# A change to a kernel

A Trainium2 kernel in raw Bass. Each change is traced through the code before it is run; then its result is given, and at the end why.

## The inputs

From the reference program:

~~~python
D_MODEL = 1024
BATCH = 1
SEQ = 512
DEPTH = 1
DEC_BATCH = 8
DEC_SEQ = 4
PAST_LEN = 256
PAGE_SIZE = 128
D_RNN = D_MODEL
RNN_BLOCKS = 16
RNN_BLOCK_W = D_RNN // RNN_BLOCKS
CONV_W = 4
LRU_C = 8.0
N_HEADS = 8
HEAD_DIM = 64
ATT_W = N_HEADS * HEAD_DIM
IDX_HEADS = 8
IDX_DIM = 64
TOPK_MAX = 256
QBLOCK = 128
N_BUCKETS = 32
MAX_DISTANCE = 128
D_FF = ((-(-8 * D_MODEL // 3) + 255) // 256) * 256
P_DIM = 256
EPS = 1e-6
IN_WIDTHS = (D_RNN, D_RNN, ATT_W, ATT_W, ATT_W, IDX_HEADS * IDX_DIM, IDX_DIM, IDX_HEADS, D_MODEL, D_MODEL)
D_IN = sum(IN_WIDTHS)
kernel_name = 'hybrid_rglru_dsa_decoder_step'
~~~

The reference program's inputs, by name, type and shape:

~~~text
x_prompt: float32 [1, 512, 1024]
x_sample: float32 [8, 4, 1024]
p_prompt: float32 [1, 1, 512, 256]
p_sample: float32 [1, 8, 4, 256]
cache_k: float32 [1, 20, 128, 8, 64]
cache_v: float32 [1, 20, 128, 8, 64]
cache_idx_k: float32 [1, 20, 128, 64]
state_rglru_h: float32 [1, 8, 1024]
state_conv: float32 [1, 8, 3, 1024]
page_table: int32 [8, 2]
rel_bias: float32 [32, 8]
norm_mix: float32 [1, 1024]
w_in: float32 [1, 1024, 6216]
conv_w: float32 [1, 4, 1024]
conv_b: float32 [1, 1024]
w_rg_a: float32 [1, 16, 64, 64]
b_rg_a: float32 [1, 1024]
w_rg_x: float32 [1, 16, 64, 64]
b_rg_x: float32 [1, 1024]
lru_lambda: float32 [1, 1024]
w_rnn_out: float32 [1, 1024, 1024]
w_att_out: float32 [1, 512, 1024]
w_o: float32 [1, 1024, 1024]
norm_ffn: float32 [1, 1024]
w_ffn_gate: float32 [1, 1024, 2816]
w_ffn_up: float32 [1, 1024, 2816]
w_ffn_down: float32 [1, 2816, 1024]
norm_ple: float32 [1, 1024]
w_ple_gate: float32 [1, 1024, 1024]
w_ple_proj: float32 [1, 256, 1024]
norm_final: float32 [1024]
~~~

## The kernel

This version passes the check below. Parts that the changes do not touch are left out, as marked.

~~~python
from contextlib import ExitStack
import numpy as np
import concourse.bass as bass
from concourse import mybir
F32 = mybir.dt.float32
F32R = mybir.dt.float32r
I32 = mybir.dt.int32
ALU = mybir.AluOpType
ACT = mybir.ActivationFunctionType
P = 128
D = 1024
DC = D // P
SEQ = 512
NB = 8
NJ = 4
NS = NB * NJ
T = SEQ + NS
HT = T // 2
TT = SEQ // P
NH = 8
HD = 64
ATT = NH * HD
HP = NH // 2
PG = 128
NPG = 2
PAST = NPG * PG
# ... lines 27 to 34 left out
LW = 640
# ... lines 36 to 41 left out
RING = 4
# ... lines 43 to 52 left out
NR = 44
# ... lines 54 to 57 left out
    def w_in(kind, j, cols=P):
        return (kind, j, [("w_in", 0, DC, W_AT[kind] + P * j, cols, "h", 0)])
    def square(kind, j, weight, operand, chunks=DC):
        return (kind, j, [(weight, 0, chunks, P * j, P, operand, 0)])
    tiles = [w_in("iq", j) for j in range(HP)] + [w_in("ik", 0, HD + NH)]
    for kind in ("q", "k", "v"):
        tiles += [w_in(kind, j) for j in range(HP)]
    tiles.append(w_in("xr", 0))
    for c in range(DC):
        tiles += [w_in("xr", c + 1)] * (c + 1 < DC) + [w_in("gr", c)]
# ... lines 68 to 72 left out
    tiles += [square("pp", j, "w_ple_proj", "p", PD // P) for j in range(DC)]
    for f0, fn in FFN_HALVES:
        for f in range(f0, f0 + fn):
            tiles += [square("gate", f, "w_ffn_gate", "h"), square("up", f, "w_ffn_up", "h")]
# ... lines 77 to 82 left out
TILES = plan_tiles()
UNITS = [(t, k, u) for t, (_, _, us) in enumerate(TILES) for k, u in enumerate(us)]
FIRST = {}
# ... lines 86 to 92 left out
    NTH[(_k, _j, _k == "down" and _u[0][1] >= FA)] = _t
LAST_UNIT = {t: n for n, (t, _, _) in enumerate(UNITS)}
# ... lines 95 to 107 stand in the diff
            jobs += ["spt", "spn"]
    for s in range(STEPS):
        jobs.append(("qk", s))
        if s == 3:
            jobs += ["st_a", "st_b"]
# ... lines 113 to 126 left out
def hybrid_decoder_step(nc, a, o):
# ... lines 128 to 130 left out
    def place(name, shape, dt=F32, over=None, plus=0):
        size = 4 * int(np.prod(shape[1:]))
        if over is None:
            spot[name] = free[0]
            free[0] += (size + 31) // 32 * 32
        else:
            spot[name] = spot[over] + plus
        assert spot[name] + size <= 229344, (name, spot[name] + size - 229344)
        return nc.alloc_sbuf_tensor_at(name, shape, dt, offset=spot[name])
# ... lines 140 to 142 left out
    h_hi = place("h_hi", [P, DC, T], F32R)
    h_lo = place("h_lo", [P, DC, T], F32R)
# ... lines 145 to 148 left out
    kT = place("kT", [P, HP, T])
# ... lines 150 to 158 left out
    prmT = place("prmT", [P, DC, NR])
# ... lines 160 to 162 left out
    stat = place("stat", [P, 64])
    sstat = place("sstat", [P, 8])
    top8 = place("top8", [P, 8])
# ... lines 166 to 171 stand in the diff
    idxp = place("idxp", [P, NB * NPG, 2, HD], F32, "act_lo")
    iks = place("iks", [P, NB, PAST], F32, "act_lo", 8192)
    prm = place("prm", [NR, D], F32, "act_lo", 17408)
# ... lines 175 to 186 left out
    vT = place("vT", [P, HP, T], F32, "x")
    ktok = [place(f"ktok{i}", [P, ATT], F32, "act_lo", 2048 * i) for i in range(2)]
    kpg = [place(f"kpg{i}", [P, NPG, ATT], F32, "act_hi", 17408 + 4096 * i) for i in range(2)]
    kts = [place(f"kts{i}", [P, HP, PAST], F32, "act_lo", 17920 + 4096 * i) for i in range(2)]
# ... lines 191 to 215 left out
    pp = place("pp", [P, DC, T], F32, "qT")
    sqacc = place("sqacc", [P, T], F32, "iqT")
    sqt = [place(f"sqt{i}", [P, T], F32, "iqT", 2176 * (1 + i)) for i in range(2)]
    rb = place("rb", [P, T], F32, "iqT", 2176 * 3)
    ytok = place("ytok", [P, TT + 1, D], F32, "h_hi")
    psD = nc.alloc_psum_tensor("psD", [P, 4, 512], F32)
    psX = [nc.alloc_psum_tensor(f"psX{i}", [P, 512], F32)[:] for i in range(4)]
    lines_d = nc.dram_tensor("bias_lines", [NH, P, LW], F32, kind="Internal").ap()
    x_d = nc.dram_tensor("x_saved", [P, DC * T], F32, kind="Internal").ap()
    ctx = ExitStack()
    with ctx:
# ... lines 227 to 230 left out
        w_loaded = sems("w_loaded", RING)
# ... lines 232 to 237 left out
        ik_dup, lines_saved, x_saved = sem("ik_dup"), sem("lines_saved"), sem("x_kept")
# ... lines 239 to 241 left out
        sq_done, rstd_v, rstd_a, diag_ok = sem("sq_done"), sem("rstd_v"), sem("rstd_a"), sem("diag_ok")
        n_t, n_hi, n_lo_v, n_lo_p = sem("n_t"), sem("n_hi"), sem("n_lo_v"), sem("n_lo_p")
        xn_ok, sq_ok, sqacc_ok, rb_v, rb_a = sem("xn_ok"), sem("sq_ok"), sem("sqacc_ok"), sem("rb_v"), sem("rb_a")
# ... lines 245 to 265 left out
        def bank(job):
            return psX[AUX[job] % 2]
        def got_tile(eng, t):
            eng.wait_ge(w_used, LAST_UNIT[t] + 1)
        def got_job(eng, job):
            eng.wait_ge(aux_done, AUX[job] + 1)
        def read_job(ins, job):
            return ins.then_inc(aux_read[AUX[job] % 2], 1)
        def read_tile(ins, t):
            return ins.then_inc(tile_read[t % 2], 1)
        def job_read(eng, job):
            n = AUX[job]
            eng.wait_ge(aux_read[n % 2], n // 2 + 1)
        def tile_is_read(eng, kind, j, last=False):
            t = NTH[(kind, j, last)]
            eng.wait_ge(tile_read[t % 2], t // 2 + 1)
        def all_read(eng, kind, n):
            tile_is_read(eng, kind, n - 2)
            tile_is_read(eng, kind, n - 1)
# ... lines 285 to 291 left out
        U = {k: FIRST[(k, 0)] for k in ("iq", "ik", "q", "k", "v", "xr", "ga", "gb", "wo", "pp", "pg")}
# ... lines 293 to 295 left out
        def _(sp):
            def load(n):
                if n >= len(UNITS):
                    return
                _, _, (w, r0, rc, c0, cc, _, _) = UNITS[n]
                if n >= RING:
                    sp.wait_ge(w_lo, n - RING + 1)
                src = a[w][0, P * r0:P * (r0 + rc), c0:c0 + cc].rearrange("(c p) n -> p c n", p=P)
                sp.dma_start(wraw[:, n % RING, 0:rc, 0:cc], src).then_inc(w_loaded[n % RING], 16)
            def pages(dst, pool, b, got):
                for g in range(NPG):
                    page = sp.value_load(pt[0:1, NPG * b + g:NPG * b + g + 1], min_val=0, max_val=n_pool - 1)
                    src = a[pool][0, bass.ds(page, 1)].rearrange("o s h d -> (o s) (h d)")
                    sp.dma_start(dst[:, g, :], src).then_inc(got, 16)
# ... lines 310 to 312 left out
            for row, name in ((R_MIX, "norm_mix"), (R_FFN, "norm_ffn"), (R_PLE, "norm_ple"), (R_CB, "conv_b"),
                              (R_BA, "b_rg_a"), (R_BX, "b_rg_x"), (R_LAM, "lru_lambda")):
                sp.dma_start(prm[row:row + 1, :], a[name]).then_inc(prm_in, 16)
            sp.dma_start(prm[R_FIN:R_FIN + 1, :], a["norm_final"].rearrange("(o d) -> o d", o=1)).then_inc(prm_in, 16)
            sp.dma_start(prm[R_CW:R_CW + CW, :], a["conv_w"][0]).then_inc(prm_in, 16)
            sp.dma_start(prm[R_SC:R_SH, :], a["state_conv"][0].rearrange("b i d -> (b i) d")).then_inc(prm_in, 16)
            sp.dma_start(prm[R_SH:NR, :], a["state_rglru_h"][0]).then_inc(prm_in, 16)
# ... lines 320 to 325 left out
            for b in range(NB):
                for g in range(NPG):
                    page = sp.value_load(pt[0:1, NPG * b + g:NPG * b + g + 1], min_val=0, max_val=n_pool - 1)
                    src = a["cache_idx_k"][0, bass.ds(page, 1)].rearrange("o s d -> (o s) d")
                    for r in range(2):
                        sp.dma_start(idxp[:, NPG * b + g, r, :], src).then_inc(idxp_in, 16)
            job_read(sp, ("x", DC - 2))
            job_read(sp, ("x", DC - 1))
            sp.dma_start(x_d, x[:].rearrange("p c t -> p (c t)")).then_inc(x_saved, 16)
            job_read(sp, "lines_a")
            job_read(sp, "lines_b")
            sp.dma_start(lines_d, lines[:].unsqueeze(1).broadcast_to([NH, P, LW])).then_inc(lines_saved, 16)
            for n in range(RING, 8):
                load(n)
            tile_is_read(sp, "ik", 0)
            sp.dma_start(ik2[HD:P, :], ikw[0:HD, :]).then_inc(ik_dup, 16)
            load(8)
            job_read(sp, "ik")
# ... lines 344 to 367 left out
            for t in range(TT + 1):
                load(17 + t)
                rows = P if t < TT else NS
                job_read(sp, ("kout", t))
                dst = (o["k_prompt"][0, 0, P * t:P * (t + 1)].rearrange("s h d -> s (h d)") if t < TT
                       else o["k_sample"][0].rearrange("b j h d -> (b j) (h d)"))
                sp.dma_start(dst, ktok[t % 2][0:rows, :]).then_inc(ktok_out[t % 2], 16)
# ... lines 375 to 382 stand in the diff
            for t in range(TT + 1):
                job_read(sp, ("vout", t))
                dst = (o["v_prompt"][0, 0, P * t:P * (t + 1)].rearrange("s h d -> s (h d)") if t < TT
                       else o["v_sample"][0].rearrange("b j h d -> (b j) (h d)"))
                sp.dma_start(dst, vtok[:, t, :] if t < TT else vtok_s[:]).then_inc(out_done, 16)
# ... lines 388 to 397 left out
            for h in range(NH):
                if h >= 2:
                    sp.wait_ge(tm_ok, TT * (h - 1))
                src = bass.AP(tensor=lines_d.tensor, offset=LW * P * h + P - 1, ap=[[LW - 1, P], [1, SEQ]])
                sp.dma_start(th[h % 2][:], src).then_inc(th_in[h % 2], 16)
# ... lines 403 to 428 left out
            for t in range(TT + 1):
# ... lines 430 to 432 left out
                dst = (o["y_prompt"][0, P * t:P * (t + 1), :] if t < TT
                       else o["y_sample"].rearrange("b j d -> (b j) d"))
                sp.dma_start(dst, ytok[0:rows, t, :]).then_inc(out_done, 16)
# ... lines 436 to 438 left out
            sp.wait_ge(x_saved, 16)
        @block.scalar
        def _(act):
# ... lines 442 to 447 left out
            def round_weights(n):
                if n >= len(UNITS):
                    return
                _, _, (_, _, rc, _, cc, _, _) = UNITS[n]
                act.wait_ge(w_loaded[n % RING], 16 * (n // RING + 1))
                if n >= RING:
                    act.wait_ge(w_used, n - RING + 1)
                sc.copy(whi[:, n % RING, 0:rc, 0:cc], wraw[:, n % RING, 0:rc, 0:cc]).then_inc(w_hi, 1)
            def norm_hi(k, c):
# ... lines 457 to 463 stand in the diff
                rows = P if t < TT else NS
                act.wait_ge(x_in[t], 16)
# ... lines 466 to 468 left out
                    act.wait_ge(pool_const, 1)
                sc.activation(junk[0:rows, :], xtok[0:rows, t, :], ACT.Square,
# ... lines 471 to 495 stand in the diff
                act.wait_ge(diag_ok, 2)
# ... lines 497 to 502 stand in the diff
            read_tile(sc.copy(two(ik2[0:HD, :]), acc(t)[0:HD]), t)
            round_weights(n + RING)
            n += 1
            def index_relu(s):
                got_job(act, ("idx", s))
# ... lines 508 to 512 left out
            def key_rows(t):
                rows = P if t < TT else NS
                got_job(act, ("kout", t))
                if t >= 2:
                    act.wait_ge(ktok_out[t % 2], 16 * (t // 2))
                else:
                    job_read(act, ("iks", 3))
                    job_read(act, ("iks", 2))
                read_job(sc.copy(ktok[t % 2][0:rows, :], bank(("kout", t))[0:rows, :]), ("kout", t))
            def value_rows(t):
                rows = P if t < TT else NS
                got_job(act, ("vout", t))
                dst = vtok[:, t, :] if t < TT else vtok_s[:]
                read_job(sc.copy(dst, bank(("vout", t))[0:rows, :]), ("vout", t))
            def past_keys(b):
                for g in range(NPG):
                    got_job(act, ("kts", b, g))
                    if b >= 2 and g == 0:
                        act.wait_ge(slogit_b, b - 1)
                    dst = kts[b % 2][:, :, PG * g:PG * (g + 1)]
                    src = bank(("kts", b, g))[:].rearrange("p (m s) -> p m s", s=PG)
                    read_job(sc.copy(dst, src), ("kts", b, g))
            for kind, dst, scale in (("q", qT, HD ** -0.5), ("k", kT, 1.0), ("v", vT, 1.0)):
                for t in tiles_of(kind):
                    j = TILES[t][1]
# ... lines 538 to 559 stand in the diff
                sc.activation(ps_s[:, g, :], ps_s[:, g, :], ACT.Exp, bias=sstat[:, g:g + 1], scale=-1.0,
                              accum_out=sstat[:, 2 + g:3 + g]).then_inc(sexp_ok, 1)
            def sample_turned():
                got_job(act, "spt")
                read_job(sc.copy(pts[:].rearrange("p a g q -> p (a g q)"), bank("spt")), "spt")
                got_job(act, "spn")
                read_job(sc.copy(ptn[:].rearrange("p g q -> p (g q)"), bank("spn")[0:NS, 0:2 * P]), "spn")
            def sample_out_hi():
                act.wait_ge(spv_b, NB)
                for h in range(2):
                    src = psX[2][HD * h:HD * (h + 1), 0:HP * 64].rearrange("p (m b h j) -> p m b h j", m=HP, b=NB, h=2)
                    for m in range(HP):
                        sc.copy(act_hi[HD * h:HD * (h + 1), 8 + m, SEQ:T].rearrange("p (b j) -> p b j", j=NJ),
                                src[:, m, :, h, :]).then_inc(so_hi, 1)
            def conv_line(c, t):
# ... lines 575 to 582 left out
                sc.copy(seqs(xe[s][:, S0:EXT])[:, :, 0:CW - 1],
                        prmT[:, c, R_SC:R_SH].rearrange("p (b i) -> p b i", b=NB)).then_inc(xe_ok, 1)
                sc.copy(xe[s][:, CW - 1:CW - 1 + HT], ps[:, 0, :]).then_inc(xe_ok, 1)
                sc.copy(xe[s][:, CW - 1 + HT:S0], ps[:, 1, 0:SEQ - HT]).then_inc(xe_ok, 1)
# ... lines 587 to 589 left out
                tile_is_read(act, "xr", c)
                if c >= 2:
                    act.wait_ge(u_ok, c - 1)
                sc.activation(xc[s][:], xe[s][:, 0:EO], ACT.Identity, scale=prmT[:, c, R_CW:R_CW + 1],
                              bias=prmT[:, c, R_CB:R_CB + 1]).then_inc(tap0, 1)
# ... lines 595 to 620 left out
            def y_upper(c):
                act.wait_ge(yt_ok, c + 1)
                sc.copy(act_hi[:, c, :], hmul[c % 2][:]).then_inc(y_hi, 1)
# ... lines 624 to 646 left out
            def attend_exp(s):
                w = P * (s % TT + 1)
                job_read(act, ("qk", s))
                sc.activation(pr[s % 3][:, 0:w], pr[s % 3][:, 0:w], ACT.Exp, bias=stat[:, 24 + s % 2:25 + s % 2],
                              scale=-1.0, accum_out=stat[:, 26 + s % 2:27 + s % 2]).then_inc(exp_ok, 1)
# ... lines 652 to 660 left out
            def attend_out_hi(m):
                act.wait_ge(pv_done, 2 * TT * (m + 1))
                sc.copy(act_hi[:, 8 + m, 0:SEQ], psX[3][:]).then_inc(o_hi, 1)
# ... lines 664 to 692 left out
            def upper(dst, k, hi_ok, scale=1.0):
                sc.activation(dst, hmul[k % 2][:], ACT.Copy, scale=scale).then_inc(hi_ok, 1)
            for j in range(DC):
# ... lines 696 to 704 left out
                if j >= 1 and j - 1 <= TT:
                    t = j - 1
                    c0, c1 = (P * t, P * (t + 1)) if t < TT else (SEQ, T)
# ... lines 708 to 718 left out
                sc.activation(sqt[i % 2][:], x[:, c, :], ACT.Square).then_inc(sq_ok, 1)
            for j in range(DC):
# ... lines 721 to 735 stand in the diff
                for f in range(fn):
# ... lines 737 to 756 left out
            act.wait_ge(rb_v, 2)
# ... lines 758 to 760 left out
            for j in range(DC):
# ... lines 762 to 768 left out
                if j >= 1:
                    square(2, j - 1)
                    sc.activation(pp[:, j - 1, :], x[:, j - 1, :], ACT.Copy,
                                  scale=prmT[:, j - 1, R_FIN:R_FIN + 1]).then_inc(xf_ok, 1)
            square(2, DC - 1)
            sc.activation(pp[:, DC - 1, :], x[:, DC - 1, :], ACT.Copy,
                          scale=prmT[:, DC - 1, R_FIN:R_FIN + 1]).then_inc(xf_ok, 1)
# ... lines 776 to 785 left out
        def _(dve):
# ... lines 787 to 792 left out
            def inverse_mean(ap, src):
# ... lines 794 to 843 stand in the diff
                w = LW // 2
                read_job(v.tensor_copy(lines[:, w * k:w * (k + 1)], bank(job)[0:NH, 0:w]), job)
            got_job(dve, "selT")
            read_job(v.tensor_copy(selT[:].rearrange("p g c -> p (g c)"), bank("selT")[:, 0:2 * NS]), "selT")
# ... lines 848 to 861 left out
            v.tensor_scalar(lru[:, 5, :], prmT[:, :, R_BX], 0.5, None, ALU.mult).then_inc(lru_v, 1)
            got_job(dve, "ik")
            kw = HD + NH
            src = bank("ik")[:, 0:(TT + 1) * kw].rearrange("p (t c) -> p t c", c=kw)
# ... lines 866 to 885 left out
            for g in range(2):
                src = bank("iwcol")[:, NH * g:NH * (g + 1)].unsqueeze(1).broadcast_to([P, NB // 2, NH])
# ... lines 888 to 918 left out
            dve.wait_ge(slogit_b, NB)
            dve.wait_ge(bias_in, 16 * 2 * NB // 2 * NJ)
# ... lines 921 to 936 left out
            def sample_out_lo():
                dve.wait_ge(so_hi, 2 * HP)
                for h in range(2):
                    rows = slice(HD * h, HD * (h + 1))
                    src = psX[2][rows, 0:HP * 64].rearrange("p (m b h j) -> p m b h j", m=HP, b=NB, h=2)
# ... lines 942 to 1052 left out
            for j in range(DC):
# ... lines 1054 to 1068 left out
                if j >= 1 and j - 1 <= TT:
                    tt = j - 1
                    c0, c1 = (P * tt, P * (tt + 1)) if tt < TT else (SEQ, T)
                    dve.wait_ge(p_hi_ok, tt + 1)
# ... lines 1073 to 1085 left out
            def row_factor(jobs):
# ... lines 1087 to 1091 left out
                v.reciprocal(rb[:], rb[:]).then_inc(rb_v, 1)
# ... lines 1093 to 1101 left out
            dve.wait_ge(rb_a, 1)
            norm(1, R_FFN, rb[:])
            k = 0
            for half, (f0, fn) in enumerate(FFN_HALVES):
                t0 = FIRST_TILE["gate"] + half * (2 * FA + DC)
                for f in range(fn):
                    t = t0 + 2 * f + 1
                    tile_is_read(dve, "gate", k)
# ... lines 1110 to 1113 left out
                    elif k == 1:
                        dve.wait_ge(n_lo_p, 8)
# ... lines 1116 to 1128 left out
            dve.wait_ge(rb_a, 2)
            norm(2, R_PLE, rb[:])
            for j in range(DC):
# ... lines 1132 to 1134 left out
                tile_is_read(dve, "pp", j)
                if j == 1:
                    dve.wait_ge(n_lo_p, 12)
# ... lines 1138 to 1152 left out
            inverse_mean(stat[:, 40:40 + TT + 1], stat[:, 40:40 + TT + 1]).then_inc(fs_v, 1)
# ... lines 1154 to 1161 left out
        def _(pool):
            g_ = nc.gpsimd
# ... lines 1164 to 1168 left out
            def lower_weights(n):
                if n >= len(UNITS):
                    return
                _, _, (_, _, rc, _, cc, _, _) = UNITS[n]
                s = n % RING
                pool.wait_ge(w_hi, n + 1)
                g_.tensor_tensor(wlo[:, s, 0:rc, 0:cc], wraw[:, s, 0:rc, 0:cc], whi[:, s, 0:rc, 0:cc].bitcast(F32),
# ... lines 1176 to 1182 stand in the diff
                if c == 0:
                    pool.wait_ge(ktok_out[0], 16 * 3)
                    pool.wait_ge(ktok_out[1], 16 * 2)
                if c == 5:
                    pool.wait_ge(spv_b, NB)
# ... lines 1188 to 1192 left out
            def own_new_keys(ap, fill):
# ... lines 1194 to 1196 left out
                return g_.affine_select(out=v, in_=v, compare_op=ALU.is_ge, fill=fill, base=NJ - 1,
                                        pattern=[[NJ, NB], [0, NJ]], channel_multiplier=-1)
            link(g_.memset(ident[:], 0.0))
            g_.affine_select(out=ident[:], in_=ident[:], compare_op=ALU.not_equal, fill=1.0, base=0,
                             pattern=[[-1, P]], channel_multiplier=1).then_inc(ident_ok, 1)
            g_.memset(stat[:], 1.0).then_inc(pool_const, 1)
# ... lines 1203 to 1213 stand in the diff
            v = sel[:].rearrange("p g (b h j) -> p (g b) h j", b=NB // 2, h=NH)
            link(g_.affine_select(out=v, in_=v, compare_op=ALU.not_equal, fill=1.0, base=0,
                                  pattern=[[-NJ, NB], [0, NH], [-1, NJ]], channel_multiplier=1))
            link(g_.memset(hm[:], 1.0))
            link(g_.affine_select(out=hm[:], in_=hm[:], compare_op=ALU.is_ge, fill=0.0, base=0,
                                  pattern=[[-NS, NB // 2], [-NJ, NH]], channel_multiplier=1))
# ... lines 1220 to 1226 stand in the diff
                    for h in range(2):
                        rows = slice(HD * h, HD * (h + 1))
                        dst = iqbd[rows].rearrange("p b (m h j) -> p b m h j", h=2, j=NJ)[:, :, :, h, :]
                        src = iqT[rows, :, SEQ:T].rearrange("p m (b j) -> p b m j", j=NJ)
                        for m in range(HP):
                            g_.tensor_copy(dst[:, :, m, :], src[:, :, m, :]).then_inc(iqbd_ok, 1)
                        pool.wait_ge(iqbd_ok, HP * (h + 1))
                if n == U["xr"]:
                    job_read(pool, ("vout", TT))
                    for s in range(2):
                        ins = g_.memset(xe[s][:, 0:CW - 1], 0.0)
                        if s:
# ... lines 1239 to 1246 stand in the diff
                        w = P * (i + 1)
                        if i == 0:
# ... lines 1249 to 1254 left out
                        g_.tensor_tensor(tm[s % 2][:, 0:w], th[h % 2][:, SEQ - w:SEQ], m[:], ALU.add).then_inc(tm_ok, 1)
# ... lines 1256 to 1266 left out
                if n == U["q"] + HP + 1:
# ... lines 1268 to 1271 left out
                    for h in range(2):
                        rows = slice(HD * h, HD * (h + 1))
                        for m in range(HP):
                            c0 = NJ * (2 * m + h)
# ... lines 1276 to 1279 left out
                    g_.memset(bd[:], 0.0).then_inc(bd_zero, 1)
# ... lines 1281 to 1292 left out
        def _(pe):
            te = nc.tensor
            def start_job(job):
                n = AUX[job]
                if n >= 2:
                    pe.wait_ge(aux_read[n % 2], n // 2)
                return bank(job)
            def end_job(ins):
                return ins.then_inc(aux_done, 1)
            def turn(out, src):
                rows = src.shape[0]
                return te.transpose(out, src, ident[0:rows, 0:rows])
            operands = {"h": (h_hi, h_lo), "y": (act_hi, act_lo), "m": (act_hi, act_lo), "f": (act_hi, act_lo),
                        "p": (p_hi, p_lo)}
            def wait_operand(n, c):
                kind = TILES[UNITS[n][0]][0]
                firsts = (0, FIRST[("gate", 0)], U["pg"])
                if n in firsts:
                    k = firsts.index(n)
                    if c % 2:
                        pe.wait_ge(n_lo_p, 4 * k + c // 2 + 1)
                    else:
                        pe.wait_ge(n_lo_v, 4 * k + c // 2 + 1)
# ... lines 1316 to 1329 left out
            def run(n, first=True, last=True):
                t, part, (_, _, rc, _, cc, operand, k0) = UNITS[n]
                parts = len(TILES[t][2])
                s = n % RING
                if first:
                    if part == 0 and t >= 2:
                        pe.wait_ge(tile_read[t % 2], t // 2)
                    pe.wait_ge(w_lo, n + 1)
                b0 = 2 * (t % 2)
                if operand == "o":
                    hi, lo = act_hi[:, 8:FA, :], act_lo[:, 8:FA, :]
                else:
                    hi, lo = operands[operand][0][:], operands[operand][1][:]
                for c in range(0 if first else rc // 2, rc if last else rc // 2):
                    wait_operand(n, k0 + c)
                    for w, m in ((whi, hi), (whi, lo), (wlo, hi)):
                        for half in range(2):
                            ins = te.matmul(psD[0:cc, b0 + half, 0:HT], w[:, s, c, 0:cc],
                                            m[:, k0 + c, HT * half:HT * (half + 1)],
                                            start=(part == 0 and c == 0 and w is whi and m is hi),
                                            stop=(part == parts - 1 and c == rc - 1 and w is wlo))
                if last:
                    ins.then_inc(w_used, 1)
            def run_around(n, work):
                run(n, last=False)
                work()
                run(n, first=False)
            def x_chunk(c):
                x_bank = start_job(("x", c))
                if c == 0:
                    for t in range(TT):
                        pe.wait_ge(x_in[t], 16)
                for t in range(TT):
                    ins = turn(x_bank[:, P * t:P * (t + 1)], xtok[:, t, P * c:P * (c + 1)])
                end_job(ins)
# ... lines 1365 to 1367 left out
            for c in range(DC):
                ins = turn(b[:, NR * c:NR * (c + 1)], prm[:, P * c:P * (c + 1)])
            end_job(ins)
            b = start_job("xs")
            pe.wait_ge(x_in[TT], 16)
# ... lines 1373 to 1379 stand in the diff
            pe.wait_ge(diag_ok, 2)
            for t in range(TT):
                ins = te.matmul(b[:, P * t:P * (t + 1)], ones[:], diag[:, t, :], start=True, stop=True)
# ... lines 1383 to 1391 stand in the diff
                for k in range(4):
                    ins = turn(b[:, P * k:P * (k + 1)], idxp[:, 4 * n + k].rearrange("p r d -> p (r d)"))
                end_job(ins)
            pe.wait_ge(small_in, 32)
            w = LW // 2
            for k, job in enumerate(("lines_a", "lines_b")):
                b = start_job(job)
                end_job(te.matmul(b[0:NH, 0:w], relb[:], onehot[:, w * k:w * (k + 1)], start=True, stop=True))
            b = start_job("selT")
            pe.wait_ge(pool_const, 2)
# ... lines 1402 to 1409 stand in the diff
            for t in range(TT + 1):
                c0, c1 = (P * t, P * (t + 1)) if t < TT else (SEQ, T)
                ins = turn(b[0:c1 - c0, kw * t:kw * (t + 1)], ikw[0:kw, c0:c1])
            end_job(ins)
            def head_rows(h):
                return slice(HD * (h % 2), HD * (h % 2) + HD)
            def index_dots(s):
                i, h = 1 + s // NH, s % NH
                job = ("idx", s)
                b = start_job(job)
                end_job(te.matmul(b[:, 0:P * (i + 1)], iqT[head_rows(h), h // 2, P * i:P * (i + 1)],
# ... lines 1421 to 1427 stand in the diff
            job_read(pe, "selT")
            b = start_job("iwcol")
# ... lines 1430 to 1443 left out
            run(U["k"])
            b = start_job("sidx")
            pe.wait_ge(rs_ok, 2)
# ... lines 1447 to 1468 stand in the diff
                job_read(pe, ("kts", q, 1))
                rows = slice(NS * (q % 4), NS * (q % 4) + NS)
                out = psX[2 + q // 4]
                for m in range(HP):
                    te.matmul(out[rows, 0:PAST], qbd[:, q, m, :], kts[q % 2][:, m, :], start=(m == 0),
                              stop=(m == HP - 1), tile_position=(0, NS * (q % 4)))
                for m in range(HP):
# ... lines 1476 to 1495 stand in the diff
                    if g == 0 and k == 0:
                        pe.wait_ge(xc_ok, c + 1)
# ... lines 1498 to 1501 left out
            def past_values(q):
                pe.wait_ge(kpg_in[q % 2], 16 * NPG * (NB // 2 + q // 2 + 1))
                g, r = q // 4, q % 4
                for m in range(HP):
                    out = psX[2][:, 64 * m + 8 * q:64 * m + 8 * q + 8]
                    c0 = NS * r + 8 * m
# ... lines 1508 to 1592 left out
            for n in range(U["gb"] + 1, U["wo"]):
                run(n)
                k = n - U["gb"]
                if k >= 2 and k % 2 == 0 and k // 2 - 1 <= TT:
                    t = k // 2 - 1
                    c0, c1 = (P * t, P * (t + 1)) if t < TT else (SEQ, T)
# ... lines 1599 to 1619 left out
            for t in range(TT + 1):
                c0, c1 = (P * t, P * (t + 1)) if t < TT else (SEQ, T)
# ... lines 1622 to 1645 left out
    arrays, ins, outs = {}, {}, {}
# ... lines 1647 to 1650 left out
        ins[name] = nc.dram_tensor(f"in_{name}", array.shape, _mybir.dt.from_np(array.dtype),
                                   kind="ExternalInput").ap()
# ... lines 1653 to 1657 left out
~~~

## The check

Each version is built for the chip and then run in the instruction-level simulator with its race detector on. The run must end, and the outputs must be finite and agree with the reference within bounds. A version can fail by a data race, a semaphore race, a deadlock, NaN or inf, wrong values, a read of memory that it has not written, or a refusal by the build. The simulator fills memory that was never written with NaN and refuses most reads of bytes that still belong to an earlier tile.

## Change 1, to the kernel above

~~~diff
--- before.py
+++ after.py
@@ -95,13 +95,14 @@
 STEPS = NH * TT
 OROW_CHUNK = 5
 def plan_aux():
-    jobs = ["prm", "xs"] + [("x", c) for c in range(4)] + ["rstd_a", "rstd_b"] + [("x", c) for c in range(4, DC)]
+    jobs = ["prm", "xs", ("x", 0), ("x", 1), "rstd_a", "rstd_b"] + [("x", c) for c in range(2, DC)]
     jobs += [("iks", n) for n in range(4)] + ["lines_a", "lines_b", "selT"]
     jobs += ["ik"] + [("idx", s) for s in range(NH * (TT - 1))] + ["iwcol", "sidx"]
     jobs += [("kout", t) for t in range(TT + 1)]
-    for b in range(NB):
+    for b in range(NB - 1):
         jobs += [("kts", b, 0), ("kts", b, 1)]
-    jobs += [("vout", t) for t in range(TT + 1)] + [("smask", 0), ("smask", 1)]
+    jobs += [("vout", 0), ("vout", 1), ("kts", NB - 1, 0), ("kts", NB - 1, 1), ("vout", 2), ("vout", 3), ("vout", TT)]
+    jobs += [("smask", 0), ("smask", 1)]
     for c in range(DC):
         jobs += [("gate", c, 0, 0), ("gate", c, 0, 1), ("gate", c, 1, 0), ("gate", c, 1, 1)]
         if c == 0:
@@ -166,6 +167,7 @@
     pt = place("pt", [1, NB * NPG], I32)
     hmul = [place(f"hmul{i}", [P, T]) for i in range(2)]
     tail = place("tail", [P, 1120])
+    nbuf = hmul + [place(f"nbuf{i}", [P, T], F32, "tail", 4 * T * i) for i in range(2)]
     xtok = place("xtok", [P, TT + 1, D], F32, "act_hi")
     rb0 = place("rb0", [P, T], F32, "act_hi", 20480)
     lines = place("lines", [NH, LW], F32, "act_hi", 22656)
@@ -375,8 +377,8 @@
             for b in range(2, NB):
                 job_read(sp, ("kts", b - 2, 1))
                 pages(kpg[b % 2], "cache_k", b, kpg_in[b % 2])
-                if 20 + b <= 24:
-                    load(20 + b)
+                if b in (2, 3, 5):
+                    load({2: 22, 3: 23, 5: 24}[b])
             for b in range(2):
                 job_read(sp, ("kts", NB - 2 + b, 1))
                 pages(kpg[b], "cache_v", b, kpg_in[b])
@@ -457,7 +459,7 @@
                 act.wait_ge(n_t, DC * k + c + 1)
                 if k and c == 0:
                     act.wait_ge(w_used, h_last[k])
-                sc.copy(h_hi[:, c, :], hmul[c % 2][:]).then_inc(n_hi, 1)
+                sc.copy(h_hi[:, c, :], nbuf[c % 4][:]).then_inc(n_hi, 1)
             def root(dst, src, signal):
                 sc.activation(dst, src, ACT.Sqrt).then_inc(signal, 1)
             for t in range(TT + 1):
@@ -471,25 +473,29 @@
                               accum_out=stat[0:rows, t:t + 1]).then_inc(sq_done, 1)
             got_job(act, "prm")
             read_job(sc.copy(prmT[:], bank("prm")[:, 0:DC * NR].rearrange("p (c r) -> p c r", r=NR)), "prm")
+            act.wait_ge(rstd_v, 2)
+            root(stat[:, 16:16 + TT + 1], stat[:, 8:8 + TT + 1], rstd_a)
             got_job(act, "xs")
             read_job(sc.copy(x[:, :, SEQ:T], bank("xs")[:, 0:DC * NS].rearrange("p (c s) -> p c s", s=NS)), "xs")
-            for c in range(0, DC, 2):
+            def x_chunk(c):
                 got_job(act, ("x", c))
                 read_job(sc.copy(x[:, c, 0:SEQ], bank(("x", c))), ("x", c))
-                if c == 2:
-                    act.wait_ge(rstd_v, 2)
-                    root(stat[:, 16:16 + TT + 1], stat[:, 8:8 + TT + 1], rstd_a)
+            x_chunk(0)
+            round_weights(0)
+            x_chunk(2)
+            x_chunk(4)
+            x_chunk(5)
+            norm_hi(0, 0)
+            x_chunk(6)
+            norm_hi(0, 1)
+            x_chunk(7)
+            for c in range(2, DC):
+                if c % 2:
+                    round_weights(c // 2)
+                norm_hi(0, c)
             job_read(act, "prm")
             link(sc.activation(lru[:, 0, :], prmT[:, :, R_LAM], ACT.Abs))
             sc.activation(lru[:, 1, :], lru[:, 0, :], ACT.Exp, scale=-1.0).then_inc(lru_a, 1)
-            for c in range(DC):
-                norm_hi(0, c)
-                if c < RING:
-                    round_weights(c)
-            for n in range(4):
-                got_job(act, ("iks", n))
-                dst = iks[:, 2 * n:2 * n + 2, :].rearrange("p b s -> p (b s)")
-                read_job(sc.copy(dst, bank(("iks", n))), ("iks", n))
             n = 0
             for t in tiles_of("iq"):
                 got_tile(act, t)
@@ -497,6 +503,11 @@
                 read_tile(sc.copy(two(iqT[:, t, :]), acc(t)), t)
                 round_weights(n + RING)
                 n += 1
+                if n == 1:
+                    for k in range(4):
+                        got_job(act, ("iks", k))
+                        dst = iks[:, 2 * k:2 * k + 2, :].rearrange("p b s -> p (b s)")
+                        read_job(sc.copy(dst, bank(("iks", k))), ("iks", k))
             t = tiles_of("ik")[0]
             got_tile(act, t)
             link(sc.copy(two(ikw[0:HD + NH, :]), acc(t)[0:HD + NH]))
@@ -538,22 +549,32 @@
                     if kind == "q":
                         for s in range(6 * j, 6 * j + 6):
                             index_relu(s)
+                    if kind == "v":
+                        if j == 0:
+                            act.wait_ge(x_saved, 16)
+                            key_rows(0)
+                        elif j == 1:
+                            key_rows(2)
+                        elif j == 2:
+                            key_rows(TT)
+                            past_keys(0)
+                        else:
+                            past_keys(2)
                     got_tile(act, t)
-                    if kind == "v" and j == 0:
-                        act.wait_ge(x_saved, 16)
                     read_tile(sc.activation(two(dst[:, j, :]), acc(t), ACT.Copy, scale=scale), t)
                     round_weights(n + RING)
                     n += 1
-                    if kind == "v":
-                        if j == 0:
-                            for tt in range(TT + 1):
-                                key_rows(tt)
-                        else:
-                            for b in (2 * j - 2, 2 * j - 1):
-                                past_keys(b)
-            for b in (6, 7):
-                past_keys(b)
-            for tt in range(TT + 1):
+                    if kind == "v" and j <= 1:
+                        key_rows(2 * j + 1)
+                    elif kind == "v":
+                        past_keys(2 * j - 3)
+            past_keys(4)
+            past_keys(5)
+            past_keys(6)
+            value_rows(0)
+            value_rows(1)
+            past_keys(7)
+            for tt in range(2, TT + 1):
                 value_rows(tt)
             def sample_exp(g):
                 job_read(act, ("smask", g))
@@ -721,15 +742,19 @@
                 round_weights(n + RING)
                 n += 1
                 square(0, j)
-            act.wait_ge(rb_v, 1)
-            root(rb[:], rb[:], rb_a)
             for j in range(DC):
                 t = FIRST_TILE["pp"] + j
-                norm_hi(1, j)
+                if j == 4:
+                    act.wait_ge(rb_v, 1)
+                    root(rb[:], rb[:], rb_a)
+                if j >= 4:
+                    norm_hi(1, j - 4)
                 got_tile(act, t)
                 read_tile(sc.copy(two(pp[:, j, :]), acc(t)), t)
                 round_weights(n + RING)
                 n += 1
+            for j in range(4, DC):
+                norm_hi(1, j)
             k = 0
             for half, (f0, fn) in enumerate(FFN_HALVES):
                 t0 = FIRST_TILE["gate"] + half * (2 * FA + DC)
@@ -794,50 +819,44 @@
                 link(v.tensor_scalar(ap, src, 1.0 / D, EPS, ALU.mult, ALU.add))
                 return v.reciprocal(ap, ap)
             def norm_scale(k, c, gain, factor):
-                i = DC * k + c
-                if c >= 2:
-                    dve.wait_ge(n_hi, i - 1)
-                    if c % 2:
-                        dve.wait_ge(n_lo_p, 4 * k + (c - 2) // 2 + 1)
-                    else:
-                        dve.wait_ge(n_lo_v, 4 * k + (c - 2) // 2 + 1)
-                v.scalar_tensor_tensor(hmul[c % 2][:], x[:, c, :], prmT[:, c, gain:gain + 1], factor,
+                if c >= 4:
+                    dve.wait_ge(n_hi, DC * k + c - 3)
+                    dve.wait_ge(n_lo_p if c % 2 else n_lo_v, 4 * k + c // 2 - 1)
+                v.scalar_tensor_tensor(nbuf[c % 4][:], x[:, c, :], prmT[:, c, gain:gain + 1], factor,
                                        ALU.mult, ALU.mult).then_inc(n_t, 1)
             def norm_lo(k, c):
                 dve.wait_ge(n_hi, DC * k + c + 1)
-                v.tensor_tensor(h_lo[:, c, :], hmul[c % 2][:], h_hi[:, c, :].bitcast(F32), ALU.subtract)\
+                v.tensor_tensor(h_lo[:, c, :], nbuf[c % 4][:], h_hi[:, c, :].bitcast(F32), ALU.subtract)\
                     .then_inc(n_lo_v, 1)
             def norm(k, gain, factor):
                 for c in range(DC):
+                    if k == 0:
+                        job_read(dve, ("x", c))
                     norm_scale(k, c, gain, factor)
-                    if c % 2 == 0:
-                        norm_lo(k, c)
+                    if c % 2:
+                        norm_lo(k, c - 1)
             v.memset(ones[:], 1.0).then_inc(ones_ok, 1)
             dve.wait_ge(ident_ok, 2)
-            got_job(dve, ("x", 1))
-            read_job(v.tensor_copy(x[:, 1, 0:SEQ], bank(("x", 1))), ("x", 1))
             dve.wait_ge(sq_done, TT + 1)
             inverse_mean(stat[:, 8:8 + TT + 1], stat[:, 0:TT + 1]).then_inc(rstd_v, 2)
-            got_job(dve, ("x", 3))
-            read_job(v.tensor_copy(x[:, 3, 0:SEQ], bank(("x", 3))), ("x", 3))
             dve.wait_ge(rstd_a, 1)
             for t in range(TT):
                 ins = v.tensor_scalar(diag[:, t, :], ident[:], stat[:, 16 + t:17 + t], None, ALU.mult)
             ins.then_inc(diag_ok, 1)
             v.tensor_scalar(diag[0:NS, TT, 0:NS], ident[0:NS, 0:NS], stat[0:NS, 16 + TT:17 + TT], None, ALU.mult)\
                 .then_inc(diag_ok, 1)
+            got_job(dve, ("x", 1))
+            read_job(v.tensor_copy(x[:, 1, 0:SEQ], bank(("x", 1))), ("x", 1))
             got_job(dve, "rstd_a")
             read_job(v.tensor_copy(rb0[:, 0:SEQ], bank("rstd_a")), "rstd_a")
             got_job(dve, "rstd_b")
             read_job(v.tensor_copy(rb0[:, SEQ:T], bank("rstd_b")[:, 0:NS]), "rstd_b")
-            for c in (5, 7):
-                got_job(dve, ("x", c))
-                read_job(v.tensor_copy(x[:, c, 0:SEQ], bank(("x", c))), ("x", c))
+            got_job(dve, ("x", 3))
+            read_job(v.tensor_copy(x[:, 3, 0:SEQ], bank(("x", 3))), ("x", 3))
             job_read(dve, "rstd_a")
             job_read(dve, "rstd_b")
             job_read(dve, "prm")
-            job_read(dve, ("x", DC - 2))
-            job_read(dve, ("x", DC - 1))
+            job_read(dve, "xs")
             norm(0, R_MIX, rb0[:])
             for k, job in enumerate(("lines_a", "lines_b")):
                 got_job(dve, job)
@@ -1176,7 +1195,7 @@
                                  ALU.subtract).then_inc(w_lo, 1)
             def norm_lo(k, c):
                 pool.wait_ge(n_hi, DC * k + c + 1)
-                g_.tensor_tensor(h_lo[:, c, :], hmul[c % 2][:], h_hi[:, c, :].bitcast(F32), ALU.subtract)\
+                g_.tensor_tensor(h_lo[:, c, :], nbuf[c % 4][:], h_hi[:, c, :].bitcast(F32), ALU.subtract)\
                     .then_inc(n_lo_p, 1)
             def y_lower(c):
                 pool.wait_ge(y_hi, c + 1)
@@ -1203,11 +1222,11 @@
             g_.memset(iwtok[:], 0.0).then_inc(ident_ok, 1)
             link(g_.memset(mask0[:], 0.0))
             link(causal(mask0[:], OFF))
-            for c in range(DC):
-                if c < RING:
-                    lower_weights(c)
-                if c % 2:
-                    norm_lo(0, c)
+            lower_weights(0)
+            for c in range(1, DC, 2):
+                norm_lo(0, c)
+                if c < DC - 1:
+                    lower_weights(1 + c // 2)
             job_read(pool, ("x", DC - 2))
             job_read(pool, ("x", DC - 1))
             link(g_.memset(sel[:], 0.0))
@@ -1220,7 +1239,7 @@
             g_.affine_select(out=hm[:], in_=hm[:], compare_op=ALU.is_ge, fill=0.0, base=NJ - 1,
                              pattern=[[NS, NB // 2], [NJ, NH]], channel_multiplier=-1).then_inc(pool_const, 1)
             for n in range(len(UNITS)):
-                if n == U["iq"] + HP - 1:
+                if n == U["q"] + 1:
                     all_read(pool, "iq", HP)
                     pool.wait_ge(n_t, DC)
                     link(g_.memset(iqbd[:], 0.0))
@@ -1239,8 +1258,9 @@
                             ins.then_inc(bd_zero, 1)
                         else:
                             link(ins)
-                if n - U["pp"] in range(1, DC, 2):
-                    norm_lo(1, n - U["pp"])
+                if n == FIRST[("gate", 0)]:
+                    for c in range(1, DC, 2):
+                        norm_lo(1, c)
                 if U["ga"] <= n < U["gb"]:
                     for s in (2 * (n - U["ga"]), 2 * (n - U["ga"]) + 1):
                         h, i = s // TT, s % TT
@@ -1373,7 +1393,7 @@
             for c in range(DC):
                 ins = turn(b[:, NS * c:NS * (c + 1)], xtok[0:NS, TT, P * c:P * (c + 1)])
             end_job(ins)
-            for c in range(4):
+            for c in range(2):
                 x_chunk(c)
             b = start_job("rstd_a")
             pe.wait_ge(ones_ok, 1)
@@ -1383,9 +1403,10 @@
             end_job(ins)
             b = start_job("rstd_b")
             end_job(te.matmul(b[:, 0:NS], ones[0:NS, :], diag[0:NS, TT, 0:NS], start=True, stop=True))
-            for c in range(4, DC):
+            for c in range(2, DC):
                 x_chunk(c)
             run(0)
+            run(1)
             pe.wait_ge(idxp_in, 16 * 2 * NB * NPG)
             for n in range(4):
                 b = start_job(("iks", n))
@@ -1402,8 +1423,9 @@
             for g in range(2):
                 ins = turn(b[:, NS * g:NS * (g + 1)], sel[:, g, :])
             end_job(ins)
-            for n in range(1, U["q"]):
+            for n in range(2, U["q"]):
                 run(n)
+            run(U["q"], last=False)
             b = start_job("ik")
             tile_is_read(pe, "ik", 0)
             kw = HD + NH
@@ -1421,7 +1443,7 @@
                                   ik2[head_rows(h), 0:P * (i + 1)], start=True, stop=True))
             pe.wait_ge(ik_dup, 16)
             for j in range(HP):
-                run(U["q"] + j)
+                run(U["q"] + j, first=j > 0)
                 for s in range(6 * j, 6 * j + 6):
                     index_dots(s)
             pe.wait_ge(iwcol_ok, 1)
@@ -1447,22 +1469,22 @@
             for g in range(2):
                 ins = te.matmul(b[0:NS, 0:SK], selT[:, g, :], rs_s[:, g, :], start=(g == 0), stop=(g == 1))
             end_job(ins)
-            for n in range(U["k"] + 1, U["v"] + 1):
+            for n in range(U["k"] + 1, U["v"]):
                 run(n)
-            all_read(pe, "k", HP)
-            for t in range(TT + 1):
+            def rows_out(kind, src, t):
                 c0, c1 = (P * t, P * (t + 1)) if t < TT else (SEQ, T)
-                b = start_job(("kout", t))
+                b = start_job((kind, t))
                 for m in range(HP):
-                    ins = turn(b[0:c1 - c0, P * m:P * (m + 1)], kT[:, m, c0:c1])
+                    ins = turn(b[0:c1 - c0, P * m:P * (m + 1)], src[:, m, c0:c1])
                 end_job(ins)
-            def past_logits(q):
+            def past_turn(q):
                 pe.wait_ge(kpg_in[q % 2], 16 * NPG * (q // 2 + 1))
                 for g in range(NPG):
                     b = start_job(("kts", q, g))
                     for m in range(HP):
                         ins = turn(b[:, PG * m:PG * (m + 1)], kpg[q % 2][:, g, P * m:P * (m + 1)])
                     end_job(ins)
+            def past_logits(q):
                 if q == 0:
                     pe.wait_ge(qbd_ok, 2 * HP)
                 job_read(pe, ("kts", q, 0))
@@ -1476,20 +1498,33 @@
                     ins = te.matmul(out[rows, PAST:SK], qbd[:, q, m, :], kT[:, m, SEQ:T], start=(m == 0),
                                     stop=(m == HP - 1), tile_position=(0, NS * (q % 4)))
                 ins.then_inc(slogit_b, 1)
-            for j in range(1, HP):
-                run(U["v"] + j)
-                past_logits(2 * j - 2)
-                past_logits(2 * j - 1)
-            run(U["xr"])
-            past_logits(6)
+            def k_rows_first():
+                all_read(pe, "k", HP)
+                rows_out("kout", kT, 0)
+            run_around(U["v"], k_rows_first)
+            rows_out("kout", kT, 1)
+            run_around(U["v"] + 1, lambda: rows_out("kout", kT, 2))
+            rows_out("kout", kT, 3)
+            def k_rows_last():
+                rows_out("kout", kT, TT)
+                past_turn(0)
+            def past_step(q):
+                past_turn(q)
+                past_logits(q - 1)
+            run_around(U["v"] + 2, k_rows_last)
+            past_step(1)
+            run_around(U["v"] + 3, lambda: past_step(2))
+            past_step(3)
+            run_around(U["xr"], lambda: past_step(4))
+            past_step(5)
+            past_step(6)
+            all_read(pe, "v", HP)
+            rows_out("vout", vT, 0)
+            rows_out("vout", vT, 1)
+            past_step(7)
+            for t in range(2, TT + 1):
+                rows_out("vout", vT, t)
             past_logits(7)
-            all_read(pe, "v", HP)
-            for t in range(TT + 1):
-                c0, c1 = (P * t, P * (t + 1)) if t < TT else (SEQ, T)
-                b = start_job(("vout", t))
-                for m in range(HP):
-                    ins = turn(b[0:c1 - c0, P * m:P * (m + 1)], vT[:, m, c0:c1])
-                end_job(ins)
             def gate_sums(c, g):
                 for k in range(2):
                     b = start_job(("gate", c, g, k))
~~~

### Trace

1. Hunks in order.
- `plan_aux`: the `rstd` jobs follow x1; vout0/1 precede kts7. Touches `AUX` parity, `psX[0/1]`, `aux_done`, `aux_read`.
- `nbuf`: `hmul` plus two buffers over `tail`.
- SP: loads 22, 23, 24 at b = 2, 3, 5.
- ACT `norm_hi`: reads `nbuf[c % 4]`.
- ACT start: `root` earlier; ACT takes x chunks 0, 2, 4, 5, 6, 7; the `iks` copies move after iq tile 0.
- ACT v loop: `key_rows`, `past_keys`, `value_rows` reordered.
- ACT pp loop: `norm_hi(1, ·)` four later.
- DVE: new waits in `norm_scale`; `norm_lo` delayed; `job_read` per chunk for k = 0.
- Pool: `nbuf`; weights and norm order; `iqbd` at `U["q"]+1`; `norm_lo(1)` at gate 0.
- PE: x order, `run(1)` early, q0 split around job "ik", v units split around jobs.

2. Numbering. prm 0, xs 1, x0 2, x1 3, rstd_a 4, rstd_b 5, x2..x7 6..11, iks 12..15. Chunk c keeps parity c % 2. Units: iq 0-3, ik 4, q 5-8, k 9-12, v 13-16, xr0 17, gr0 19 (xr1 is 18). Each job is read once: ACT 0, 1, 2, 6, 8, 9, 10, 11; DVE 3, 4, 5, 7. `start_job` lets job n start only after n // 2 reads of its bank, so `aux_read` increments stay ordered across two engines.

3. Size of `nbuf`. Two buffers of 4·544 = 2176 bytes end at 4352; `tail` holds 4·1120 = 4480. It fits. Other users of `tail` are in lines left out.

4. Opening: can it cycle? ACT: squares, prm, wait `rstd_v` 2. DVE gives `rstd_v` after `sq_done` 5, with no x job before it now. `root` gives `rstd_a`, DVE writes `diag`, reads job 3, then 4, 5, 7. PE job 4 needs `diag_ok` 2 and two bank-0 reads (prm, x0), both on ACT before any blocking wait. Job 5 needs xs and x1. Job 8 needs job 6 (ACT); job 9 needs job 7 (DVE). Job 10 needs job 8, read before `norm_hi(0, 0)`. DVE `norm_scale(0,0)` needs jobs 0, 1, 2, 4, 5 only. `norm_hi(0,1)` needs `n_t` 2: x1 read. No cycle.

5. Norm 0 through `nbuf`. DVE order: scale0, scale1, lo0, scale2, scale3, lo2, scale4, and so on. scale4 rewrites `nbuf[0]`: waits `n_hi` ≥ 1 and `n_lo_v` ≥ 4k+2−1 = 1 (lo0). scale5: `n_hi` ≥ 2, `n_lo_p` ≥ 1 (pool chunk 1). scale6: `n_hi` ≥ 3, `n_lo_v` ≥ 2 (chunk 2). scale7: `n_hi` ≥ 4, `n_lo_p` ≥ 2 (chunk 3). Both readers of each slot are covered. Pool: lower0, lo1, lower1 (needs `w_hi` 2, given by `round_weights(1)` at c = 3), lo3. ACT `norm_hi(0,5)` needs `n_t` 6, which needs pool lo1 only; `norm_hi(0,7)` needs pool lo3, after lower1, already given. `round_weights` 2 and 3 come at c = 5, 7. Reads of `x` are each preceded by `job_read(dve, ("x", c))` and by "xs". The chain ends.

6. `run(1)` before `iks`. `run(0)` needs `n_lo_p` 4; `run(1)` needs `w_lo` 2 and uses banks 2-3 of `psD`, no tile read. ACT after tile 0 calls `round_weights(4)`, which needs load 4. SP issues it after `job_read(sp, "lines_a")` and "lines_b". Job lines_a is 16 and needs eight bank-0 reads, the last two being iks0 and iks2; lines_b, 17, needs iks3.

7. That is a suspicion: does ACT wait for load 4 before reading `iks`? The new ACT code for t = 0 is `got_tile`, `act.wait_ge(diag_ok, 2)`, `read_tile(...)`, `round_weights(n + RING)`, `n += 1`, then `if n == 1:` the `iks` copies. With n = 0 this is `round_weights(4)`, whose first line gives `act.wait_ge(w_loaded[0], 16 * (4 // 4 + 1))` = 32. `w_loaded[0]` gets 16 from load 0 and the second 16 from load 4.

8. When does SP issue load 4? The printed SP order is: `idxp` DMAs, `job_read(sp, ("x", ...))`, the `x_d` save, `job_read(sp, "lines_a")`, `job_read(sp, "lines_b")`, the `lines_d` DMA, then `for n in range(RING, 8): load(n)`. So load 4 follows `aux_read[0]` ≥ 16 // 2 + 1 = 9 and `aux_read[1]` ≥ 9. No earlier load 4 can lie in left-out lines, since the loop starts at `RING` = 4.

9. Can `aux_read[0]` reach 9? Bank-0 jobs read without ACT's `iks` block: 0, 2, 4, 6, 8, 10, six increments. PE runs iks0 (job 12, needs 6) and iks1 (job 13, needs 6 on bank 1: jobs 1, 3, 5, 7, 9, 11). For iks2, job 14, `start_job` waits `aux_read[0]` ≥ 7, which only ACT's `read_job(sc.copy(dst, bank(("iks", k))), ...)` with k = 0 supplies. ACT stands before that line, in `round_weights(4)`. DVE stands at `got_job(dve, "lines_a")`, `aux_done` ≥ 17, with `aux_done` at 14.

10. The cycle: ACT waits `w_loaded[0]` ≥ 32; SP waits `aux_read[0]` ≥ 9; PE waits `aux_read[0]` ≥ 7; the seventh increment is on ACT after its wait. In the earlier version the four `iks` copies stood before the iq loop, so ACT read them before `round_weights(4)` and the lines jobs went through. The move puts them behind it. Pool enters its unit loop later and adds nothing to `aux_read` or `w_loaded` in the printed lines. Every schedule stops here.

11. Is anything met earlier? `nbuf2/3` are written by scale2 and scale3 before their first read, behind `n_t`. The `root` read of `stat[:, 8:13]` is behind `rstd_v` 2, and DVE's read of `stat[:, 16:21]` is behind `rstd_a`. ACT's copies out of jobs 9 and 11 follow `got_job`. The first scales now start before x6 and x7 are transposed; `rb0` at byte 20480 of `act_hi` lies just past `xtok` (5·1024·4 = 20480 bytes), so they do not overlap. The operands of the moved instructions are SBUF or PSUM on ACT and DVE, SBUF only on Pool, all legal. No earlier fault shows.

12. Later places, briefly. The v section: PE order kout0 (inside unit 13), kout1, kout2, kout3, kout4, kts0..6, vout0/1, kts7, vout2..4 equals the new `AUX` order, and ACT reads in that order. `past_keys(2)` waits `slogit_b` 1, given by `past_logits(0)` in `past_step(1)`. `run(U["q"], last=False)` needs tile 3 read and `w_lo` 6, both before job "ik". For k = 1, 2 the first four scales have no wait in `norm_scale` on earlier users of `tail`; the deciding lines are left out.

13. Weighing. The wait cycle among ACT, SP and PE in steps 7 to 10 follows from printed lines alone and holds on every schedule, right after iq tile 0 is read. The open question about `tail` in later norms lies beyond that point and is never reached. The run is expected to hang with ACT at `w_loaded[0]` ≥ 32.

Verdict before the run: it deadlocks (chance of passing: 3 in 100).

### Result

The version deadlocked.

~~~text
DeadlockException: Deadlock detected!
simulate(): machine quiescent with 39 timeline(s) still parked — deadlock:
  core 0 I-1381: parked on SemWait { wait: SyncWait { sync_type: semaphore, id: 100, ant_name: Some("w_loaded0"), wait_mode: sem_ge_imm, wait_value: Some(32), wait_reg: None }, receive_overhead_ns: 4 }
  core 0 I-2878: parked on SemWait { wait: SyncWait { sync_type: semaphore, id: 109, ant_name: Some("aux_done"), wait_mode: sem_ge_imm, wait_value: Some(17), wait_reg: None }, receive_overhead_ns: 7 }
  core 0 I-419: parked on SemWait { wait: SyncWait { sync_type: semaphore, id: 110, ant_name: Some("aux_read0"), wait_mode: sem_ge_imm, wait_value: Some(9), wait_reg: None }, receive_overhead_ns: 0 }
[cut]
~~~

## Trying a fix

Steps 7 to 10 found this fault. The printed part shows I-1381 at `w_loaded0` 32, I-2878 at `aux_done` 17 and I-419 at `aux_read0` 9, which are the waits given there to ACT, DVE and SP. The rest is cut. The `iks` copies must precede `round_weights(4)`.

~~~diff
--- before.py
+++ after.py
@@ -502,11 +502,11 @@
                 act.wait_ge(diag_ok, 2)
                 read_tile(sc.copy(two(iqT[:, t, :]), acc(t)), t)
-                round_weights(n + RING)
-                n += 1
-                if n == 1:
+                if n == 0:
                     for k in range(4):
                         got_job(act, ("iks", k))
                         dst = iks[:, 2 * k:2 * k + 2, :].rearrange("p b s -> p (b s)")
                         read_job(sc.copy(dst, bank(("iks", k))), ("iks", k))
+                round_weights(n + RING)
+                n += 1
             t = tiles_of("ik")[0]
             got_tile(act, t)
~~~

With the copies first, jobs 12 and 14 raise `aux_read[0]` to 8, so PE starts `lines_a`; DVE reads it for the ninth count, and `lines_b` follows likewise. SP then issues load 4. The copies need only PE past `run(1)`, whose weights are ready by then. The counts of the v section likely close, and those of norm 1 close in the printed lines. The risk is in left-out users of `tail`, `vtok` and `xe`, where the new order may expose a race. Chance of passing: 72 in 100.

The patched version passed the check.

The run confirms the cure (not run on a chip); the order and the rest of the change stay. Load 4 already waited for the copies, so the new order puts nothing before `round_weights(4)` that it did not already need. "must precede" is too strong: SP could issue `load(RING)` before `job_read(sp, "lines_a")`. "need only PE past `run(1)`" omits `pe.wait_ge(idxp_in, 16 * 2 * NB * NPG)`. That norm 1 closes "in the printed lines" guesses at left-out ones.

## Why change 1 failed

The full ring has four engines. ACT's wait for load 4 stands before the bank read that PE needs, PE's wait before the job that DVE needs, DVE's wait before the ninth bank-0 read that SP needs, and SP's wait before load 4. A chip would hang too (not run): the Trainium skill, "Debugging Trainium Hangs", lists unsatisfiable semaphore waits as a cause of hangs.

The trace in hindsight. The trace's forecast was right, and steps 7 to 10 decided it. The PE wait at 7 is not among the printed lines of the message but follows from `start_job`. Steps 10 and 13 leave DVE out of the cycle, though it owes the ninth count that SP waits for; step 9 gives its wait. Two statements in step 4 are false. The x0 read is not "before any blocking wait": it stands behind `act.wait_ge(rstd_v, 2)` and the `got_job` waits. `norm_scale(0,0)` does not need jobs 0, 1, 2, 4 and 5 "only": DVE must first pass `got_job` for x1 and x3, jobs 3 and 7. Neither closes a cycle in the opening.

Steps 3 and 12 left open the other users of `tail`, which lie in left-out lines. The patched version keeps `nbuf` over `tail` and passed with the race detector on. Step 12 did not trace the norm 1 rotation. The failing version stopped before it; the patched version ran through it with those lines unchanged.

To carry over. When a block that frees a shared buffer, such as a PSUM bank, is moved later on its engine, list each wait it now stands behind and follow that wait's increment to its issuer. If that issuer first waits, directly or through other engines, for something that only the moved block can let go ahead, here a later job of the same bank, the engines wait on each other.
